# A change to a kernel

A Trainium2 kernel in raw Bass. Each change is traced through the code before it is run; then its result is given, and at the end why.

## The inputs

From the reference program:

~~~python
D_MODEL = 1024
BATCH = 1
SEQ = 256
DEPTH = 2
CHUNK = 64
N_A_LAYERS = max(1, DEPTH // 2)
N_B_LAYERS = DEPTH - N_A_LAYERS
N_HEADS = 16
HEAD_DIM = D_MODEL // N_HEADS
Q_BLOCK = 128
CONV_K = 31
N_EXPERTS = 16
N_GROUPS = 4
EXPERTS_PER_GROUP = N_EXPERTS // N_GROUPS
TOP_K = 2
D_EXPERT = D_MODEL
MOE_BLOCK = 256
ALPHA = (2.0 * DEPTH) ** 0.25
BETA = (8.0 * DEPTH) ** -0.25
LN_EPS = 1e-5
kernel_name = "yoco_conformer_fox_grouped_moe_deepnorm"
_drawn_inputs = setup_inputs
def setup_inputs(seed: int = 0) -> dict:
    key = jax.random.key(seed)
    ks = jax.random.split(key, 32)
    D, H, F, E = D_MODEL, N_HEADS, D_EXPERT, N_EXPERTS
    f32 = jnp.float32
    def nrm(i, shape, scale):
        return jax.random.normal(ks[i], shape, f32) * scale
    w_kvf = jnp.concatenate([
        nrm(20, (D, D), D ** -0.5),
        nrm(21, (D, D), BETA * D ** -0.5),
        nrm(22, (D, H), 0.1 * D ** -0.5)], axis=1)
    return {
        "x": nrm(0, (BATCH, SEQ, D), 1.0),
        "c": nrm(1, (BATCH, D), 1.0),
        "w_ada": nrm(2, (DEPTH, D, 6 * D), 0.1 * D ** -0.5),
        "b_ada": nrm(3, (DEPTH, 6 * D), 0.01),
        "ln_mix_g": 1.0 + nrm(4, (DEPTH, D), 0.02),
        "ln_mix_b": nrm(5, (DEPTH, D), 0.02),
        "ln_ffn_g": 1.0 + nrm(6, (DEPTH, D), 0.02),
        "ln_ffn_b": nrm(7, (DEPTH, D), 0.02),
        "w_pw1": nrm(8, (N_A_LAYERS, D, 2 * D), D ** -0.5),
        "b_pw1": nrm(9, (N_A_LAYERS, 2 * D), 0.01),
        "w_dw": nrm(10, (N_A_LAYERS, CONV_K, 1, D), CONV_K ** -0.5),
        "b_dw": nrm(11, (N_A_LAYERS, D), 0.01),
        "conv_ln_g": 1.0 + nrm(12, (N_A_LAYERS, D), 0.02),
        "conv_ln_b": nrm(13, (N_A_LAYERS, D), 0.02),
        "w_pw2": nrm(14, (N_A_LAYERS, D, D), BETA * D ** -0.5),
        "b_pw2": nrm(15, (N_A_LAYERS, D), 0.01),
        "w_ada_kv": nrm(16, (D, 2 * D), 0.1 * D ** -0.5),
        "b_ada_kv": nrm(17, (2 * D,), 0.01),
        "w_kvf": w_kvf,
        "b_f": 1.0 + 4.0 * jax.random.uniform(ks[23], (H,), f32),
        "w_q": nrm(24, (N_B_LAYERS, D, D), D ** -0.5),
        "w_o": nrm(25, (N_B_LAYERS, D, D), BETA * D ** -0.5),
        "router_w": nrm(26, (D, E), D ** -0.5),
        "router_b": nrm(27, (E,), 0.01),
        "w_gate": nrm(28, (DEPTH, E, D, F), D ** -0.5),
        "w_up": nrm(29, (DEPTH, E, D, F), D ** -0.5),
        "w_down": nrm(30, (DEPTH, E, F, D), BETA * F ** -0.5),
    }
def setup_inputs(seed=0):
    import zlib
    import numpy as np
    out = dict(_drawn_inputs(seed))
    spreads = {}
    factors = {'b_pw1': 3.617, 'conv_ln_g': 3.615, 'b_ada_kv': 4.046}
    for name, (base, spread) in spreads.items():
        noise = np.random.default_rng([zlib.crc32(name.encode()), seed]).standard_normal(out[name].shape)
        drawn = base * np.exp(spread * noise) if base else spread * noise
        out[name] = __import__('jax').numpy.asarray(drawn.astype(out[name].dtype))
    for name, factor in factors.items():
        out[name] = (out[name] * factor).astype(out[name].dtype)
    return out
~~~

## The kernel

This version passes the check below. Parts that the changes do not touch are left out, as marked.

~~~python
import collections
import math
from contextlib import ExitStack
import concourse.bass as bass
from concourse import mybir
F32 = mybir.dt.float32
I32 = mybir.dt.int32
ALU = mybir.AluOpType
ACT = mybir.ActivationFunctionType
AX = mybir.AxisListType
P = 128
BANK = 512
# ... lines 13 to 18 left out
def trunk_kernel(nc, x, c, w_ada, b_ada, ln_mix_g, ln_mix_b, ln_ffn_g, ln_ffn_b,
# ... lines 20 to 22 left out
    DEPTH, E, D, F = w_gate.shape
    SEQ = x.shape[1]
    TAPS = w_dw.shape[1]
    HEADS = b_f.shape[0]
# ... lines 27 to 29 left out
    KD = D // P
    KH = KD // 2
# ... lines 32 to 36 left out
    NC = QUART // P
    assert HALF == BANK and SLOTS * STRIPS == P
# ... lines 39 to 45 left out
    ADA_G = 4
# ... lines 47 to 50 left out
    L_PW2 = L_ADA0_G2 + ADA_G
    L_ADAKV = L_PW2 + 2
# ... lines 53 to 59 left out
    L_WO = L_ADA1_G2 + ADA_G
    L_MOE1 = L_WO + 2
# ... lines 62 to 64 left out
    home, earlier, due, opens = [], [], [], {}
    waiting, last_in, landings = collections.deque(range(RING)), {}, collections.Counter()
    for i in range(LOADS):
        l = next((l for l, first in enumerate((L_MOE0, L_MOE1)) if first <= i < first + 6 * E), None)
        if l is not None and i == (L_MOE0, L_MOE1)[l] + RING:
# ... lines 70 to 72 left out
        if l is None:
# ... lines 74 to 77 left out
        earlier.append(None if i in opens else last_in.get(s))
# ... lines 79 to 82 left out
        if index in BY_VECTOR:
# ... lines 84 to 95 left out
    pw1_cols = w_pw1[0].rearrange("(h p k) (v j f) -> j h p (k v) f", h=2, k=KH, v=2, f=PW1_F)
# ... lines 97 to 105 left out
    with ctx:
# ... lines 107 to 112 left out
        ring = sb("ring", [P, RING, KH * D])
        xs = sb("xs", [P, TT, D])
        hs = sb("hs", [P, TT, D])
        work = sb("work", [P, 7168 + KD * SEQ])
        hT = work[:, 7168:7168 + KD * SEQ].rearrange("p (k t) -> p k t", k=KD)
        rows = sb("rows", [P, BANK])
# ... lines 119 to 125 left out
        before = sb("before", [P, P])
# ... lines 127 to 184 left out
        assert at[0] <= 7168 + KD * SEQ - EXTRA * KH * D
        spare = work[:, 7168 + KD * SEQ - KH * D:7168 + KD * SEQ]
# ... lines 187 to 189 left out
        CV = part(KD * SEQ, to="p (k t) -> p k t", k=KD)
        colrows = part(D)
        brow = part(D)
        SG = part(2 * SEQ, to="p (b t) -> p b t", b=2)
        crstd = part(SEQ)
        taps4 = CV[:, KD - 1, :].rearrange("p (g k m) -> p g k m", g=4, k=KD)
        at[0] = 0
        KT = part(KD * SEQ, to="p (k t) -> p k t", k=KD)
        QT = part(KD * SEQ, to="p (k t) -> p k t", k=KD)
        V = part(TT * D, to="p (t d) -> p t d", t=TT)
        fparts = part(2 * SEQ, to="p (b t) -> p b t", b=2)
        part(2 * 2 * HEADS)
        fz, fe = (part(TT * HEADS, to="p (t h) -> p t h", t=TT) for _ in range(2))
        at[0] = 7168 - SEQ
        nfc = part(SEQ)
        hflat = hs[:, :, :].rearrange("p t d -> p (t d)")
        last_gain = hflat[:, 0:D]
        XT_all = xs[:, :, :].rearrange("p t d -> p (t d)")
        PAIRS = HEADS // 2
        PR = hflat[:, 0:4 * 3 * P].rearrange("p (b r n) -> p b r n", b=2, r=2)
# ... lines 210 to 215 stand in the diff
            return a.rearrange("p (t n) -> p t n", t=TT)
        rT = xs[:, :, :].rearrange("p t d -> p (t d)").rearrange("p (k t) -> p k t", k=KD)
        at[0] = 3 * KD * SEQ
        ltok = part(TT * HEADS, to="p (t h) -> p t h", t=TT)
        rmax, nmax, rsum, rinv = (part(2 * HEADS, to="p (i s) -> p i s", i=PAIRS) for _ in range(4))
        PRT = [hflat[:, 4 * 3 * P:5 * 3 * P], part(3 * P)]
        assert at[0] <= 7168 - SEQ
        PS = ctx.enter_context(nc.psum_tensor("PS", [P, 8, BANK], F32))
        B_GATE, B_UP, B_Y, B_M = 4, 5, 6, 7
        gate_ps, up_ps, X_ps, XT_ps = (PS[:, b, 0:QUART] for b in (4, 5, 6, 7))
        hhT_ps, y_ps, GWT_ps = (PS[:, b, QUART:2 * QUART] for b in (4, 7, 6))
        def sums(t, s):
            at = QUART * (STRIPS * t + s) if STRIPS == 2 else BANK * s + QUART * t
            return PS[:, at // BANK, at % BANK:at % BANK + QUART]
        landed = [[sem(f"landed{i}_{part}") for part in range(2)] for i in range(RING + EXTRA)]
        half_free = sem("half_free")
        expert_free = sem("expert_free")
        vector_free = sem("vector_free")
        consts = sem("consts")
# ... lines 235 to 268 left out
        ada_added = sem("ada_added")
        spread = sem("spread")
        spread_used = sem("spread_used")
# ... lines 272 to 287 left out
        z_ready = sem("z_ready")
# ... lines 289 to 357 left out
        o_copied = sem("o_copied")
# ... lines 359 to 366 left out
        def shifted(n):
            tile = hT[:, :, :].rearrange("p k t -> p (k t)")
            return tile[:, (n % SHIFTS) * SHIFTED:(n % SHIFTS + 1) * SHIFTED]
        def by_chunk(a):
            return a.rearrange("s (h p k) -> s h k p", h=2, k=KH)
        def sums_chunks(t, h):
            tile = PS[:, 2 * h:2 * h + 2, QUART * t:QUART * (t + 1)]
            return tile.rearrange("s b (p k) -> s b p k", k=KH)
        def hs_chunks(t, h):
            tile = hs[:, t, h * HALF:(h + 1) * HALF]
            return tile.rearrange("s (k b p) -> s b p k", b=2, k=KH)
        def chunks(tile, t):
            return tile[:, t, :].rearrange("s (h k p) -> s h k p", h=2, k=KH)
# ... lines 380 to 392 left out
        def _(sp):
            def load(index, source):
                if index in opens:
                    sp.wait_ge(logits_parted, 2 * opens[index] + 2)
                elif earlier[index] is not None:
# ... lines 398 to 400 left out
                for h in range(2):
                    if L_PW1 <= index < L_ADA0_G1:
                        to, of = where[:, h].rearrange("p (r f) -> p r f", f=PW1_F), source[h]
                    elif len(source.shape) == 3:
                        n = source.shape[1] // 2
                        to, of = where[:, h].rearrange("p (k f) -> p k f", k=n), source[:, n * h:n * (h + 1)]
                    else:
                        to, of = where[:, h].rearrange("p (c f) -> p c f", c=NC), source[:, h]
                    sp.dma_start(to, of).then_inc(landed[home[index]][h], 16)
# ... lines 410 to 425 left out
            load_pair(L_PW2, pw2_h)
# ... lines 427 to 434 left out
            load_pair(L_WO, wo_h)
            load_experts(L_MOE1, 1)
        @block.gpsimd
        def _(pool):
# ... lines 439 to 487 left out
            for h in range(2):
                pool.dma_start(rw[:, KH * h:KH * (h + 1), :],
                              router_w[HALF * h:HALF * (h + 1), :].rearrange("(p k) e -> p k e", p=P)).then_inc(router_in, 16)
            pool.dma_start(rbias[:, :], router_b.rearrange("(o e) -> o e", o=1).to_broadcast([P, E])).then_inc(router_in, 16)
            for h in range(2):
                pool.dma_start(wf[:, KH * h:KH * (h + 1), :],
# ... lines 494 to 526 left out
        def _(act):
# ... lines 528 to 534 left out
            for l in range(DEPTH):
                load_rows(BIAS_ROW + 12 * l, b_ada[l].rearrange("(r n) -> r n", n=BANK))
            load_rows(BIAS_KV, b_ada_kv.rearrange("(r n) -> r n", n=BANK))
            for n, w in enumerate((ln_mix_g, ln_mix_b, ln_ffn_g, ln_ffn_b)):
                for h in range(2):
                    load_rows(NORM_ROWS[h] + 2 * n, w[:, h * BANK:(h + 1) * BANK])
# ... lines 541 to 548 left out
            def copy_hT_by_tile(of, ready):
                act.wait_ge(acol_ready, ready)
                act.wait_ge(h_turned, 4 * turned[0] + 3)
                for k in range(KH):
                    last = act.activation(by_token_tile(hT[:, k, :]), token_tiles(k), ACT.Identity,
                                          bias=acol[:, of, 1, k:k + 1], scale=acol[:, of, 0, k:k + 1])
# ... lines 555 to 557 left out
            def copy_hT(scale, shift, ready=None):
                if ready is not None:
                    act.wait_ge(acol_ready, ready)
                for b in (0, 2):
                    act.wait_ge(h_turned, 4 * turned[0] + b + 1)
                    for k in (2 * b, 2 * b + 1):
                        last = act.activation(hT[:, k, :], PS[:, b, (k % 2) * SEQ:(k % 2 + 1) * SEQ], ACT.Identity,
                                              bias=shift[:, k:k + 1], scale=scale[:, k:k + 1])
                    last.then_inc(hT_by_act, 1)
                turned[0] += 1
            cols = [0]
            def copy_cols(bank, first, end):
                cols[0] += 1
                act.wait_ge(col_done, cols[0])
                act.activation(mcol[:, first:end, :, :].rearrange("p r v k -> p (r v k)").rearrange("p (r q j) -> p j q r", q=4, j=4),
                               PS[:, bank, :].rearrange("p (j q r) -> p j q r", j=4, q=4)[:, :, :, first:end],
                               ACT.Copy).then_inc(col_copied, 1)
            def keep_g2(l):
                act.wait_ge(g2_spread, l + 1)
                act.activation(g2b, PS[:, (7, 6)[l], BANK - QUART:BANK], ACT.Copy).then_inc(g2_kept, 1)
# ... lines 578 to 584 stand in the diff
                    norms[0] += 1
                    shifts[0] += 1
                    act.wait_ge(shift_ready, shifts[0])
                    act.activation(chunks(hs, t)[:, 1], by_chunk(xs[:, t, :])[:, 1], ACT.Identity, bias=negm[:, t:t + 1],
                                   scale=rstd[:, t:t + 1]).then_inc(n_half, 1)
                copy_cols(bank, first, end)
                keep_g2(l)
            def moe_root():
                for t in range(TT):
                    act.wait_ge(ln_var, norms[0] + 1)
                    act.activation(rstd[:, t:t + 1], mv[:, t, 1:2], ACT.Sqrt, bias=eps[:, 0:1]).then_inc(ln_sd, 1)
                    norms[0] += 1
                if norms[0] < 2 * TT * DEPTH:
                    shifts[0] += 1
                    act.wait_ge(shift_ready, shifts[0])
                    for t in range(TT):
                        act.activation(hs_chunks(t, 1), sums_chunks(t, 1), ACT.Identity, bias=negm[:, t:t + 1],
                                       scale=rstd[:, t:t + 1]).then_inc(n_half, 1)
            def moe(l):
                def residual_T(chunks_of, done):
# ... lines 605 to 607 left out
                    last.then_inc(done, 1)
                residual_T(range(2), rT_ready)
                act.wait_ge(logits_parted, 2 * l + 1)
                act.activation(parts[:, 0, :], PS[:, B_GATE, 0:SEQ], ACT.Copy).then_inc(parts_kept, 1)
# ... lines 612 to 615 left out
                def take_x(n):
                    act.wait_ge(X_summed, n + l)
                    act.activation(Xg, X_ps, ACT.Copy).then_inc(X_copied, 1)
                def hidden_of(n, j):
# ... lines 620 to 623 left out
                    act.activation(hhT_all[:, bass.ds(j * QUART, QUART)], hhT_ps, ACT.Copy).then_inc(hhT_kept, 1)
                def gated(n, j):
                    act.wait_ge(XT_copied, n + l)
                    act.activation(XT_all[:, bass.ds(j * QUART, QUART)], XT.rearrange("p c s -> p (c s)"), ACT.Copy).then_inc(XT_kept, 1)
# ... lines 628 to 630 left out
                def raised(n, j):
                    act.wait_ge(hh_turned, n)
                    act.activation(hhT_all[:, bass.ds(j * QUART, QUART)], hhT_ps, ACT.Copy).then_inc(hhT_kept, 1)
                def result_of(n, j):
                    act.wait_ge(hhT_kept, n + 1)
                    act.wait_ge(yb_copied, n)
                    act.activation(hhT.rearrange("p c s -> p (c s)"), hhT_all[:, bass.ds(j * QUART, QUART)],
                                   ACT.Copy).then_inc(hhT_copied, 1)
# ... lines 639 to 665 left out
            act.activation(colv[:, :, :], PS[:, 6, 0:KD * 40].rearrange("p (k r) -> p k r", r=40)[:, :, 0:NROWS],
                           ACT.Copy).then_inc(cols_copied, 1)
# ... lines 668 to 670 left out
            def copy_taps():
                act.wait_ge(taps_spread, 1)
                spread4 = PS[:, 7, 0:4 * 64].rearrange("p (g k m) -> p g k m", g=4, k=KD)
                act.activation(taps4[:, :, :, 0:FOURS - 1], spread4[:, :, :, 0:FOURS - 1], ACT.Copy).then_inc(taps_copied, 1)
                act.activation(taps4[0:96, :, :, FOURS - 1:FOURS], spread4[0:96, :, :, FOURS - 1:FOURS],
                               ACT.Copy).then_inc(taps_copied, 1)
            act.wait_ge(cols_copied, 1)
            for f in range(KD):
# ... lines 679 to 685 left out
                if f == 4:
                    act.wait_ge(lncol_done, 1)
                    norm_cols = PS[:, 5, 0:64].rearrange("p (j h v) -> p j h v", j=4, h=2)
                    act.activation(lncol[:, :, :].rearrange("p v (h j) -> p j h v", h=2), norm_cols, ACT.Copy)
                    act.activation(rescol[:, :, :].rearrange("p v (h j) -> p j h v", h=2), norm_cols[:, :, :, 0:4], ACT.Copy,
                                   scale=ALPHA).then_inc(lncol_in, 1)
            def take_shifted(n):
# ... lines 693 to 695 left out
                act.activation(shifted(n), PS[:, 5 + n % 3, 0:SHIFTED], ACT.Copy).then_inc(shift_copied, 1)
# ... lines 697 to 712 left out
            for k in range(KD):
                act.wait_ge(cnorm_ready, k + 1)
                act.activation(hT[:, k, :], CV[:, k, :], ACT.Silu, bias=colv[:, k, ROW_LNB:ROW_LNB + 1],
                               scale=colv[:, k, ROW_LNG:ROW_LNG + 1]).then_inc(z_ready, 1)
# ... lines 717 to 721 left out
            for b in range(4):
                act.wait_ge(k_done, 1)
                act.activation(KT[:, 2 * b:2 * b + 2, :], PS[:, b, :].rearrange("p (k t) -> p k t", k=2),
                               ACT.Copy).then_inc(k_copied, 1)
            copy_cols(1, 4, 5)
            for kk in range(2):
                act.wait_ge(f_parted, kk + 1)
                act.activation(fparts[:, kk, :], PS[:, 2 + kk, 0:SEQ], ACT.Copy).then_inc(f_kept, 1)
# ... lines 730 to 734 left out
            def take_q(i):
                act.wait_ge(q_done, i + 1)
                act.activation(QT[:, i, :], PS[:, (i + 1) % 2, SEQ:2 * SEQ], ACT.Copy,
# ... lines 738 to 749 left out
            def take_pT(i):
# ... lines 751 to 753 left out
                act.activation(PRT[1], PS[:, 3, 0:3 * P], ACT.Copy).then_inc(pT_copied, 1)
            def take_o(i):
                act.wait_ge(o_done, i + 1)
                act.activation(QT[:, i, :], PS[:, i % 2, 0:SEQ], ACT.Copy).then_inc(o_copied, 1)
            for i in range(2):
                take_q(i)
            for i in range(PAIRS + 2):
                if i < PAIRS:
                    probs(i)
                if 1 <= i < PAIRS - 1:
# ... lines 764 to 766 left out
                if 1 <= i <= PAIRS:
# ... lines 768 to 772 left out
            act.activation(last_gain, PS[:, 6:8, :].rearrange("p b n -> p (b n)"), ACT.Copy).then_inc(gain_kept, 1)
# ... lines 774 to 779 left out
        def _(pe):
            def quarter(index, k, n):
                return slot(index).rearrange("p (k f) -> p k f", k=n)[:, k, :]
            def arrived(index, part):
                pe.wait_ge(landed[home[index]][part], due[index])
# ... lines 785 to 790 left out
            def bias_rows(index, bank):
# ... lines 792 to 796 left out
                for q in range(4):
                    row = BIAS_KV + q if l is None else BIAS_ROW + 12 * l + 4 * g + q
                    of_one = q >= 2 if l is None else 2 * g + q // 2 in (1, 2, 4, 5)
                    from_row = (row_or_one if of_one else ident)[:, row:row + 1].to_broadcast([P, 32])
                    last = pe.matmul(PS[32 * q:32 * q + 32, bank, :], from_row, rows[:, :], start=(index in BY_VECTOR),
                                     stop=False, tile_position=(0, 32 * q), skip_group_check=True)
            def ada_load(index, j, bank):
                if j == (ADA_G - 1 if index == L_ADAKV else 2):
                    bias_rows(index, bank)
                for kk in range(2):
                    k = 2 * j + kk
                    arrived(index + j, kk)
                    for q in range(4):
                        last = pe.matmul(PS[32 * q:32 * q + 32, bank, :], cact[:, k:k + 1].to_broadcast([P, 32]),
                                         quarter(index + j, kk, 2)[:, q * BANK:(q + 1) * BANK],
                                         start=(k == 0), stop=(k == KD - 1), tile_position=(0, 32 * q),
                                         skip_group_check=True)
# ... lines 814 to 824 left out
            def spread_row(row, bank):
                n = spreads[0]
                if n >= 2:
                    pe.wait_ge(spread_used, n - 1)
                for i in range(2):
                    strip = slice(row(i) // 32 * 32, row(i) // 32 * 32 + 32)
                    last = pe.matmul(PS[:, bank + i, :], ident[strip, row(i):row(i) + 1].to_broadcast([32, P]), rows[strip, :],
                                     start=True, stop=True, tile_position=(strip.start, 0), skip_group_check=True)
# ... lines 833 to 836 left out
            def spread_g2(l):
                for q in range(STRIPS):
                    s, first, row = 2 + q // 2, QUART * (q % 2), 32 * (2 + q // 2) + 3 * l + 3
                    last = pe.matmul(PS[32 * q:32 * q + 32, (7, 6)[l], BANK - QUART:BANK],
                                     ident[32 * s:32 * s + 32, row:row + 1].to_broadcast([32, 32]),
                                     rows[32 * s:32 * s + 32, first:first + QUART], start=True, stop=True,
                                     tile_position=(32 * s, 32 * q), skip_group_check=True)
                last.then_inc(g2_spread, 1)
            def columns(bank):
                for j in range(4):
                    last = pe.transpose(PS[:, bank, P * j:P * (j + 1)], rows[:, j:BANK:4], ident[:, :])
# ... lines 848 to 850 left out
            def spread_mod(l, v, bank):
                spread_row(lambda i: 32 * (2 * (v % 2) + i) + 1 + 3 * l + v // 2, bank)
# ... lines 853 to 855 left out
            def turn_h(chunk, norms=None):
                for t in range(TT):
                    if norms is not None:
# ... lines 859 to 867 left out
            def turn_by_tile(norms, t):
                pe.wait_ge(h_ready, TT * (norms - 1) + t + 1)
                pe.wait_ge(n_half, TT * (norms - 1) + t + 1)
                for k in range(KD):
                    last = pe.transpose(PS[:, k // KH * 2 + t, k % KH * P:(k % KH + 1) * P], hs[:, t, k * P:(k + 1) * P],
                                        ident[:, :])
                    if k % KH == KH - 1:
# ... lines 875 to 877 left out
            def turn_n(norms):
                turn_h(lambda t, k: hs[:, t, k * P:(k + 1) * P], norms)
            def h_there(k):
                by = (hT_by_act, hT_by_dve)[k // 2 % 2]
                pe.wait_ge(by, 2 * hs_turned[0] - 1 + k // KH)
            def all_h_there():
                h_there(KD - 3)
                h_there(KD - 1)
            def project(index, banks, done, chunk_ready=None, moving=hT, between=None, begun=False):
                for h in range(2):
                    if h == 1 and between is not None:
                        between()
                    for kk in range(KH):
                        k = KH * h + kk
                        if kk % 2 == 0:
                            arrived(index + h, kk // 2)
                        if chunk_ready is not None:
                            pe.wait_ge(chunk_ready, k + 1)
                        for t in range(TT):
                            for q in range(2):
                                last = pe.matmul(PS[:, banks + 2 * t + q, :], moving[:, k, t * P:(t + 1) * P],
                                                 quarter(index + h, kk, KH)[:, q * BANK:(q + 1) * BANK],
                                                 start=(k == 0 and not begun), stop=(k == KD - 1), skip_group_check=True)
                                if k == t == q == 0:
                                    behind(last)
                    if h == 0:
# ... lines 904 to 922 stand in the diff
                                last.then_inc(half_free, 1)
# ... lines 924 to 932 stand in the diff
                    last = pe.matmul(PS[32 * q:32 * q + 32, 7, :], ones[:, 0:32], acc_g2[:, q * BANK:(q + 1) * BANK],
                                     start=False, stop=True, tile_position=(0, 32 * q), skip_group_check=True)
                    if q == 0:
                        behind(last)
                last.then_inc(ada_done, 1)
                turn_by_tile(2 * l + 1, 0)
                pe.wait_ge(ada_added, adas[0])
                columns(5)
                spread_g2(l)
                turn_by_tile(2 * l + 1, 1)
            def project_T(index, banks, done, between=()):
                for h in range(2):
                    for kk in range(KH):
                        k = KH * h + kk
                        if kk % 2 == 0:
                            arrived(index + h, kk // 2)
                        for f in range(KD):
                            last = pe.matmul(PS[:, banks + f // 2, (f % 2) * SEQ:(f % 2 + 1) * SEQ],
                                             quarter(index + h, kk, KH)[:, f * P:(f + 1) * P], hT[:, k, :],
                                             start=(k == 0 and f % 2 == 0), stop=(k == KD - 1),
                                             skip_group_check=True)
# ... lines 954 to 959 left out
                last.then_inc(done, 1)
                owed[0] = 1
            def moe(index, l):
                pe.wait_ge(router_in, ROUTER)
                all_h_there()
                for kk in range(2):
                    for q in range(4):
                        last = pe.matmul(PS[32 * q:32 * q + 32, (B_GATE, B_M)[kk], 0:SEQ],
                                         rw[:, 2 * q:2 * q + 2, :].rearrange("p k e -> p (k e)"), hT[:, 2 * q + kk, :],
                                         start=True, stop=True, tile_position=(0, 32 * q), skip_group_check=True)
                    last.then_inc(logits_parted, 1)
                pe.matmul(PS[:, B_UP, 2 * E:(2 + TT) * E].rearrange("p (t e) -> p t e", t=TT), ones[0:1, :],
                          rbias[0:1, :].unsqueeze(1).to_broadcast([1, TT, E]), start=True, stop=False, skip_group_check=True)
                pe.wait_ge(parts_kept, l + 1)
                pe.wait_ge(parts_copied, l + 1)
                for t in range(TT):
                    for kk in range(2):
                        last = pe.matmul(PS[:, B_UP, 2 * E + t * E:2 * E + (t + 1) * E],
                                         parts[:, kk, t * P:(t + 1) * P], lane[:, kk * E:(kk + 1) * E],
                                         start=False, stop=(kk == 1), skip_group_check=True)
                last.then_inc(logits_done, 1)
                def residual():
                    pe.wait_ge(rT_ready, 2 * (l + 1))
                    for t in range(TT):
                        for k in range(KD):
                            for half in range(2):
                                of = slice(64 * half, 64 * half + 64)
                                bank, at = 2 * (k // KH) + half, QUART * t + k % KH
                                pe.matmul(PS[:, bank, at:at + QUART - 3:KH], rT[of, k, t * P:(t + 1) * P], ident[of, of],
                                          start=(t == 0 and k % KH == 0), stop=True, tile_position=(64 * half, 0),
                                          skip_group_check=True)
# ... lines 991 to 1001 left out
                def sum_x(n):
                    pe.wait_ge(G_built, n + 2 * l)
                    for t in range(TT):
                        for q in range(STRIPS):
                            last = pe.matmul(X_ps[SLOTS * q:SLOTS * (q + 1), :], G[:, t, :],
                                             hs[:, t, q * QUART:(q + 1) * QUART], start=(t == 0),
                                             stop=(t == TT - 1), tile_position=(0, SLOTS * q),
                                             skip_group_check=True)
# ... lines 1010 to 1017 left out
                def strips(load, h, rows, dst, signal):
                    for kk in range(KH):
                        if kk % 2 == 0:
                            arrived(load + h, kk // 2)
                        q, cc = divmod(KH * h + kk, NC)
                        for s in range(STRIPS):
                            last = pe.matmul(dst[SLOTS * s:SLOTS * (s + 1), :], rows[:, cc, SLOTS * q:SLOTS * (q + 1)],
                                             quarter(load + h, kk, KH)[:, QUART * s:QUART * (s + 1)],
                                             start=(h == 0 and kk == 0), stop=(h == 1 and kk == KH - 1),
                                             tile_position=(0, SLOTS * s), skip_group_check=True)
# ... lines 1028 to 1040 left out
                def combine(n, closes=False):
                    pe.wait_ge(yb_copied, n)
                    pe.wait_ge(GWT_copied, n)
                    for t in range(TT):
                        for s in range(STRIPS):
                            last = pe.matmul(sums(t, s),
# ... lines 1047 to 1049 left out
                                      skip_group_check=True)
# ... lines 1051 to 1129 left out
            turn_h(lambda t, k: by_chunk(xs[:, t, :])[:, k // KH, k % KH, :])
# ... lines 1131 to 1140 left out
            for f in range(KD):
                if f == 2:
                    pe.wait_ge(cols_copied, 1)
                    for q in range(4):
                        for s in range(4):
                            of_shift = colv[:, :, s:TAPS:4]
                            last = pe.matmul(PS[32 * s:32 * s + 32, 7, 64 * q:64 * (q + 1)].rearrange("p (k m) -> p k m", k=KD)[:, :, 0:of_shift.shape[2]],
                                             ident[:, 32 * q:32 * q + 32], of_shift, start=True, stop=True,
                                             tile_position=(0, 32 * s), skip_group_check=True)
                    last.then_inc(taps_spread, 1)
                if f == 3:
                    for j in range(4):
                        of_norms = ident[:, :].rearrange("p (q r) -> p q r", q=4)[:, 2:4, NORM_ROW % 32:NORM_ROW % 32 + 8]
                        last = pe.matmul(PS[:, 5, 16 * j:16 * (j + 1)].rearrange("p (h v) -> p h v", h=2), rows[:, j:BANK:4],
                                         of_norms, start=True, stop=True, skip_group_check=True)
# ... lines 1156 to 1161 left out
                for g in range(2):
                    for k in range(KD):
                        if f % 2 == g == 0 and k % KH == 0:
                            arrived(L_PW1 + f // 2, k // KH)
                        if f == g == 0 and k % 2 == 0:
                            h_there(k)
                        last = pe.matmul(PS[:, f % 4, g * SEQ:(g + 1) * SEQ],
                                         tile[:, k, g, (f % 2) * P:(f % 2 + 1) * P],
                                         hT[:, k, :], start=(k == 0), stop=(k == KD - 1), skip_group_check=True)
# ... lines 1171 to 1176 left out
            def shift_u(i):
                f = CONV_PE[i]
                pe.wait_ge(u_ready, f + 1)
                for q in range(4):
# ... lines 1181 to 1183 left out
                    for s in range(4):
                        last = pe.matmul(PS[32 * s:32 * s + 32, 5 + n % 3, 0:SHIFTED], ident[:, 32 * q:32 * q + 32],
                                         U[:, f, s:s + SHIFTED], start=True, stop=True, tile_position=(0, 32 * s),
                                         skip_group_check=True)
# ... lines 1188 to 1190 left out
            def conv_fours(i):
# ... lines 1192 to 1194 left out
                for m in range(FOURS):
                    for q in range(4):
                        last = pe.matmul(PS[32 * q:32 * q + 32, f % 4, 0:SEQ], stacks(i)[:, q, m, :],
                                         shifted(4 * i + q)[:, 4 * m:4 * m + SEQ], start=(m == 0), stop=(m == FOURS - 1),
                                         tile_position=(0, 32 * q), skip_group_check=True)
# ... lines 1200 to 1207 left out
                ada_load(L_ADA0_G1, j, 4)
            BY_DVE = KD - len(CONV_PE)
            order = list(range(BY_DVE - 2)) + list(CONV_PE) + list(range(BY_DVE - 2, BY_DVE))
            for i, k in enumerate(order):
                if k in CONV_PE:
                    pe.wait_ge(conv_stacked, CONV_PE.index(k) + 1)
                else:
                    pe.wait_ge(conv_summed, k + 1)
                last = pe.matmul(PS[:, 7, 0:SEQ], ones[:, :], CV[:, k, :], start=(i == 0), stop=(i == KD - 1))
            last.then_inc(mean_done, 1)
            pe.wait_ge(brow_in, 16 * 4)
            for t in range(TT):
                for q in range(2):
                    r = 32 * (2 * t + q)
                    pe.matmul(PS[:, 2 * q + t, :], ones[r:r + 1, :], brow[r:r + 1, q * BANK:(q + 1) * BANK],
                              start=True, stop=False, skip_group_check=True)
            for k in range(KD):
                pe.wait_ge(sq_ready, k + 1)
                last = pe.matmul(PS[:, 6, 0:SEQ], ones[:, :], hflat[:, k * SEQ:(k + 1) * SEQ],
                                 start=(k == 0), stop=(k == KD - 1))
# ... lines 1228 to 1234 stand in the diff
            for j in range(ADA_G - 1):
                ada_load(L_ADA1_G1, j, 6)
            turn_n(2)
            ada_load(L_ADA1_G1, ADA_G - 1, 6)
            all_h_there()
            def ffn_rows():
                pe.wait_ge(ada_added, 5)
                spread_ln(2, 0, 6)
                spread_ln(3, 0, 4)
            def sum_acc():
                pe.wait_ge(k_copied, 4)
                pe.wait_ge(acc_ready, 2)
                bias_rows(L_ADA1_G0, 0)
                for q in range(4):
                    last = pe.matmul(PS[32 * q:32 * q + 32, 0, :], ones[:, 0:32], acc[:, q * BANK:(q + 1) * BANK],
                                     start=False, stop=True, tile_position=(0, 32 * q), skip_group_check=True)
                last.then_inc(ada_done, 1)
            project_T(L_WK, 0, k_done, between=(ffn_rows,))
            pe.wait_ge(spread_used, 3)
# ... lines 1254 to 1256 left out
            for kk in range(2):
                for q in range(4):
                    last = pe.matmul(PS[32 * q:32 * q + 32, 2 + kk, 0:SEQ], wf[:, 2 * q:2 * q + 2, :].rearrange("p k e -> p (k e)"),
                                     hT[:, 2 * q + kk, :], start=True, stop=True, tile_position=(0, 32 * q),
                                     skip_group_check=True)
# ... lines 1262 to 1272 left out
            def query(i):
                if i >= 5:
                    pe.wait_ge(o_copied, i - 4)
                for k in range(KD):
                    if i == 0 and k % 2 == 0:
                        arrived(L_WQ + k // KH, k % KH // 2)
# ... lines 1279 to 1282 left out
                    last = pe.matmul(PS[:, (i + 1) % 2, SEQ:2 * SEQ],
                                     quarter(L_WQ + k // KH, k % KH, KH)[:, i * P:(i + 1) * P], hT[:, k, :],
                                     start=(k == 0), stop=(k == KD - 1), skip_group_check=True)
                    if i == PAIRS - 1 and k == KH - 1:
                        last.then_inc(half_free, 1)
                last.then_inc(q_done, 1)
                if i == PAIRS - 1:
# ... lines 1290 to 1292 left out
            for r in (0, HD):
                pe.matmul(PS[r:r + HEADS, 3, 0:P], ltok[:, 0, :], upto[:, :], start=True, stop=True,
                          tile_position=(0, r), skip_group_check=True)
                pe.matmul(PS[r:r + HEADS, 3, P:2 * P], ltok[:, 0, :], ones[:, :], start=True, stop=False,
                          tile_position=(0, r), skip_group_check=True)
                last = pe.matmul(PS[r:r + HEADS, 3, P:2 * P], ltok[:, 1, :], upto[:, :], start=False, stop=True,
                                 tile_position=(0, r), skip_group_check=True)
# ... lines 1300 to 1303 left out
            def scores(i):
# ... lines 1305 to 1307 left out
                for t in range(TT):
                    o, n = (0, P)[t], (t + 1) * P
                    for r in range(2):
                        h = slice(HD * r, HD * r + HD)
                        pe.matmul(PS[:, 4 + 2 * (i % 2) + r, o:o + n], QT[h, i, t * P:(t + 1) * P], KT[h, i, 0:n],
                                  start=True, stop=False, tile_position=(HD * r, 0), skip_group_check=True)
                    for r in range(2):
                        h = slice(HD * r, HD * r + HD)
                        one = HD * r + 2 * i + r
                        last = pe.matmul(PS[:, 4 + 2 * (i % 2) + r, o:o + n], ident[h, one:one + 1].to_broadcast([HD, P]),
                                         nfc[h, 0:n], start=False, stop=True, tile_position=(HD * r, 0),
                                         skip_group_check=True)
                last.then_inc(s_done, 1)
            def turn_probs(i):
                pe.wait_ge(p_ready, i + 1)
                if i >= 1:
                    pe.wait_ge(pT_copied, 2 * i)
                for r in range(2):
                    for n in range(3):
                        last = pe.transpose(PS[:, 2 + r, n * P:(n + 1) * P], PR[:, i % 2, r, n * P:(n + 1) * P], ident[:, :])
                        if r == n == 0:
                            behind(last)
                last.then_inc(p_turned, 1)
            def weigh(i):
                pe.wait_ge(pT_copied, 2 * i + 2)
                pe.wait_ge(q_copied, min(i + 4, PAIRS))
                if i >= 2:
                    pe.wait_ge(o_copied, i - 1)
                for k in range(TT):
                    for r in range(2):
                        h = 2 * i + r
                        last = pe.matmul(PS[HD * r:HD * r + HD, i % 2, k * P:SEQ], V[:, k, h * HD:(h + 1) * HD],
# ... lines 1340 to 1345 stand in the diff
                if 1 <= i < PAIRS - 1:
                    query(i + 1)
                if 1 <= i <= PAIRS:
# ... lines 1349 to 1356 stand in the diff
            spread_ln(3, 1, 4)
        @block.vector
        def _(dve):
            chain = [0]
            def link(ins):
                chain[0] += 1
                ins.then_inc(dchain, 1)
                dve.wait_ge(dchain, chain[0])
            turned, adas, spreads, norms = [0], [0], [0], [0]
            def copy_hT(scale, shift, ready=None):
                if ready is not None:
                    dve.wait_ge(acol_ready, ready)
                for b in (1, 3):
                    dve.wait_ge(h_turned, 4 * turned[0] + b + 1)
                    for k in (2 * b, 2 * b + 1):
                        last = dve.tensor_scalar(hT[:, k, :], PS[:, b, (k % 2) * SEQ:(k % 2 + 1) * SEQ],
                                                 scale[:, k:k + 1], shift[:, k:k + 1], ALU.mult, ALU.add)
                    last.then_inc(hT_by_dve, 1)
                turned[0] += 1
            def copy_hT_by_tile(of, ready):
                dve.wait_ge(acol_ready, ready)
                dve.wait_ge(h_turned, 4 * turned[0] + 4)
                for k in range(KH, KD):
                    last = dve.tensor_scalar(by_token_tile(hT[:, k, :]), token_tiles(k),
                                             acol[:, of, 0, k:k + 1], acol[:, of, 1, k:k + 1], ALU.mult, ALU.add)
# ... lines 1382 to 1391 left out
            def lane_sums(index, into, done, before_it=0):
                freed = frees(index) - 1
                made = [0, 0]
                for k in range(KD):
# ... lines 1396 to 1399 left out
                    for h in range(2):
                        part_of = slice(h * 2 * BANK, (h + 1) * 2 * BANK)
# ... lines 1402 to 1407 left out
                        if k == KD - 1:
                            last.then_inc(done, 1)
# ... lines 1410 to 1416 left out
                dve.wait_ge(done, before_it + 2)
                dve.sem_inc(vector_free, 1)
            def spread_banks(b):
                dve.wait_ge(spread, spreads[0] + 1)
                spreads[0] += 1
                return PS[:, b:b + 2, :].rearrange("p b n -> p (b n)")
            def with_row(bank, dst, src, op, done=None):
                row = spread_banks(bank)
                for t in range(TT):
                    last = dve.tensor_tensor(dst(t), src(t), row if done is not None else by_chunk(row), op)
                    if done is not None:
                        last.then_inc(done, 1)
                if done is None:
                    last.then_inc(spread_used, 1)
                    dve.wait_ge(spread_used, spreads[0])
            def keep_x(banks):
                x_of = lambda t: by_chunk(xs[:, t, :])
                with_row(banks[0], x_of, lambda t: chunks(hs, t), ALU.mult)
                with_row(banks[1], x_of, x_of, ALU.add)
            def close_mixer(l, index, ada_next):
                lane_sums(index, acc_g2, acc_g2_ready, 2 * l)
                spreads[0] += 1
                dve.wait_ge(spread_used, spreads[0])
# ... lines 1440 to 1446 stand in the diff
                def variance(t):
                    dve.bn_aggr(mv[:, t, :], stats[:, t, 0:2, :].rearrange("p q s -> p (q s)")).then_inc(ln_var, 1)
                def normalise(t):
                    dve.wait_ge(ln_sd, norms[0] + t + 1)
                    link(dve.reciprocal(rstd[:, t:t + 1], rstd[:, t:t + 1]))
                    dve.scalar_tensor_tensor(out=negm[:, t:t + 1], in0=mv[:, t, 0:1], scalar=-1.0, in1=rstd[:, t:t + 1],
                                             op0=ALU.mult, op1=ALU.mult).then_inc(shift_ready, 1)
                    dve.tensor_scalar(chunks(hs, t)[:, 0], by_chunk(xs[:, t, :])[:, 0], mv[:, t, 0:1], rstd[:, t:t + 1],
                                      ALU.subtract, ALU.mult).then_inc(h_ready, 1)
                piece(0, 0)
                link(piece(0, 1))
                variance(0)
                piece(1, 0)
                normalise(0)
                link(piece(1, 1))
                variance(1)
                add_ada(*ada_next)
                normalise(1)
                norms[0] += 2
            def close_moe(l, done=None):
# ... lines 1467 to 1470 left out
                link(last)
# ... lines 1472 to 1475 left out
                link(dve.reciprocal(rstd[:, :], rstd[:, :]))
                if done is None:
# ... lines 1478 to 1486 left out
                for t in range(TT):
                    link(dve.scalar_tensor_tensor(out=xs[:, t, :].rearrange("p (b n) -> p b n", b=STRIPS),
# ... lines 1489 to 1491 left out
                    dve.scalar_tensor_tensor(out=xs[:, t, :], in0=xs[:, t, :], scalar=rstd[:, t:t + 1], in1=offset,
                                             op0=ALU.mult, op1=ALU.add).then_inc(done, 1)
            def wins(result, values, rows, op):
# ... lines 1495 to 1497 left out
                link(dve.tensor_tensor(r_beats[:, 0:rows], mine, others, ALU.subtract))
                link(dve.tensor_tensor(r_beats[:, 0:rows], r_beats[:, 0:rows],
                                       beaten_by[:, :, :].unsqueeze(1).to_broadcast([P, rows, n, n]), ALU.is_gt))
                link(dve.tensor_reduce(result, r_beats[:, 0:rows], AX.X, op))
            def moe(l):
# ... lines 1503 to 1515 left out
                link(dve.tensor_reduce(r_s[:, :], lg, AX.X, ALU.max))
# ... lines 1517 to 1523 left out
                link(dve.scalar_tensor_tensor(out=wg, in0=r_rk[:, :, :], scalar=PER - 1.0, in1=eg, op0=ALU.is_ge, op1=ALU.mult))
                link(dve.tensor_reduce(r_gs[:, :, :].rearrange("p t g -> p (t g)"), wg, AX.X, ALU.add))
# ... lines 1526 to 1530 left out
                link(dve.tensor_tensor(r_over[:, :, :], PS[:, B_M, 0:E].unsqueeze(2).to_broadcast([P, E, SEQ // SLOTS]),
                                       limits[:, :].unsqueeze(1).to_broadcast([P, E, SEQ // SLOTS]), ALU.is_gt))
                link(dve.tensor_reduce(r_n[:, :], r_over[:, :, :], AX.X, ALU.add))
                dve.tensor_copy(blocks_i[:, :], r_n[0:1, :]).then_inc(counted, 1)
                link(dve.tensor_tensor(r_before[:, :, :], ahead[:, :, :],
                                       r_n[:, :].unsqueeze(1).to_broadcast([P, E, E]), ALU.mult))
                link(dve.tensor_reduce(r_start[:, :], r_before[:, :, :], AX.X, ALU.add))
                dve.wait_ge(pos_done, l + 1)
                dve.wait_ge(sel_ready, l + 1)
                link(dve.scalar_tensor_tensor(out=r_pos[:, :, :],
# ... lines 1541 to 1543 left out
                link(dve.tensor_tensor(r_pos[:, :, :], r_pos[:, :, :], r_sel[:, :, :], ALU.mult))
# ... lines 1545 to 1618 left out
                link(dve.tensor_tensor(wg, wg, gb, ALU.mult))
                link(dve.tensor_reduce(r_s[:, :], r_w[:, :, :], AX.X, ALU.add))
                link(dve.reciprocal(r_s[:, :], r_s[:, :]))
                link(dve.tensor_tensor(r_wn[:, :, 0:E], r_w[:, :, :], r_s[:, :].unsqueeze(2).to_broadcast([P, TT, E]), ALU.mult))
# ... lines 1623 to 1664 left out
            link(dve.memset(U[:, :, PAD + SEQ:PAD + SEQ + 1], 0.0))
# ... lines 1666 to 1673 left out
            for step, f, *taps in DVE_STEPS:
# ... lines 1675 to 1703 left out
                for i in range(count):
                    for fc, j0 in zip(f, first):
# ... lines 1706 to 1710 left out
                        else:
                            dve.wait_ge(dchain, tap_done[fc])
                            ins = dve.scalar_tensor_tensor(out=CV[:, fc, :], in0=U[:, fc, j:j + SEQ],
# ... lines 1714 to 1729 left out
            link(dve.reciprocal(crstd, crstd))
# ... lines 1731 to 1742 left out
            for t in range(TT):
                for q in range(2):
                    dve.wait_ge(v_done, 1)
                    dve.tensor_copy(V[:, t, q * BANK:(q + 1) * BANK], PS[:, 4 + 2 * t + q, :]).then_inc(v_copied, 1)
# ... lines 1747 to 1749 left out
            link(dve.tensor_tensor(fz, PS[:, 7, 0:TT * HEADS].rearrange("p (t h) -> p t h", t=TT),
                                   bf[:, :].unsqueeze(1).to_broadcast([P, TT, HEADS]), ALU.add))
            link(dve.tensor_scalar(fe, fz, -1.0, None, ALU.mult))
# ... lines 1753 to 1761 left out
            def row_max(i):
# ... lines 1763 to 1769 left out
                link(last)
                dve.tensor_scalar(nmax[:, i, :], rmax[:, i, :], -1.0, None, ALU.mult).then_inc(nmax_ready, 1)
            def shares(i):
                dve.wait_ge(exp_done, i + 1)
                link(dve.reciprocal(rinv[:, i, :], rsum[:, i, :]))
# ... lines 1775 to 1784 left out
            for i in range(PAIRS + 1):
                if i < PAIRS:
# ... lines 1787 to 1814 left out
~~~

## The check

Each version is built for the chip and then run in the instruction-level simulator with its race detector on. The run must end, and the outputs must be finite and agree with the reference within bounds. A version can fail by a data race, a semaphore race, a deadlock, NaN or inf, wrong values, a read of memory that it has not written, or a refusal by the build. The simulator fills memory that was never written with NaN and refuses most reads of bytes that still belong to an earlier tile.

## Change 1, to the kernel above

~~~diff
--- before.py
+++ after.py
@@ -210,6 +210,9 @@
         acc = QT.rearrange("p k t -> p (k t)")
         acc_g2 = work[:, 0:4 * BANK]
         g1_row = colrows
+        G1_BANK = (4, 6)
+        def y_bank(l, t, q):
+            return 4 if (l, t, q) == (1, 0, 0) else 2 * q + t
         def token_tiles(k):
             return PS[:, k // KH * 2:k // KH * 2 + 2, k % KH * P:(k % KH + 1) * P]
         def by_token_tile(a):
@@ -578,7 +581,7 @@
             norms, shifts = [0], [0]
             def mixer_root(l, bank, first, end):
                 act.wait_ge(spread, (1, 4)[l])
-                act.activation(g1_row, PS[:, 4:6, :].rearrange("p b n -> p (b n)"), ACT.Copy).then_inc(spread_used, 1)
+                act.activation(g1_row, PS[:, G1_BANK[l]:G1_BANK[l] + 2, :].rearrange("p b n -> p (b n)"), ACT.Copy).then_inc(spread_used, 1)
                 for t in range(TT):
                     act.wait_ge(ln_var, norms[0] + 1)
                     act.activation(rstd[:, t:t + 1], mv[:, t, 1:2], ACT.Sqrt, bias=eps[:, 0:1]).then_inc(ln_sd, 1)
@@ -904,19 +907,20 @@
                         last.then_inc(half_free, 1)
                 last.then_inc(done, 1)
                 owed[0] = 1
-            def project_pieces(index, l, moving, chunk_ready=None, begun=False):
+            def product(index, l, moving, chunk_ready, t, q, k):
+                h, kk = divmod(k, KH)
+                if t == q == 0:
+                    if kk % 2 == 0:
+                        arrived(index + h, kk // 2)
+                    pe.wait_ge(chunk_ready, k + 1)
+                return pe.matmul(PS[:, y_bank(l, t, q), :], moving[:, k, t * P:(t + 1) * P],
+                                 quarter(index + h, kk, KH)[:, q * BANK:(q + 1) * BANK],
+                                 start=(k == 0 and l == 1), stop=(k == KD - 1), skip_group_check=True)
+            def project_pieces(index, l, moving, chunk_ready, done=0):
                 for t in range(TT):
                     for q in range(2):
-                        for k in range(KD):
-                            h, kk = divmod(k, KH)
-                            if t == q == 0:
-                                if kk % 2 == 0:
-                                    arrived(index + h, kk // 2)
-                                if chunk_ready is not None:
-                                    pe.wait_ge(chunk_ready, k + 1)
-                            last = pe.matmul(PS[:, 2 * q + t, :], moving[:, k, t * P:(t + 1) * P],
-                                             quarter(index + h, kk, KH)[:, q * BANK:(q + 1) * BANK],
-                                             start=(k == 0 and not begun), stop=(k == KD - 1), skip_group_check=True)
+                        for k in range(done if t == q == 0 else 0, KD):
+                            last = product(index, l, moving, chunk_ready, t, q, k)
                             if k == t == q == 0:
                                 behind(last)
                             if t == q == 1 and k == KH - 1:
@@ -924,9 +928,10 @@
                         last.then_inc(y_ready, 1)
                         if t == q == 0:
                             pe.wait_ge(ada_added, (2, 6)[l])
-                            spread_mod(l, 2, 4)
+                            spread_mod(l, 2, G1_BANK[l])
                 owed[0] = 1
             def close_mixer(index, l):
+                pe.wait_ge(spread_used, (1, 4)[l])
                 bias_rows(index, 7)
                 pe.wait_ge(acc_g2_ready, 2 * (l + 1))
                 for q in range(4):
@@ -1228,7 +1233,7 @@
             last.then_inc(var_done, 1)
             for j in range(2, ADA_G):
                 ada_load(L_ADA0_G1, j, 4)
-            project_pieces(L_PW2, 0, hT, chunk_ready=z_ready, begun=True)
+            project_pieces(L_PW2, 0, hT, z_ready)
             close_mixer(L_ADA0_G2, 0)
             ada_load(L_ADAKV, 0, 6)
             moe(L_MOE0, 0)
@@ -1340,6 +1345,7 @@
                                          PRT[r][:, 2 * k * P:(2 + k) * P], start=(k == 0), stop=True,
                                          tile_position=(0, HD * r), skip_group_check=True)
                 last.then_inc(o_done, 1)
+            EARLY = PAIRS - 3
             for i in range(PAIRS + 2):
                 if i < PAIRS:
                     scores(i)
@@ -1349,8 +1355,9 @@
                     turn_probs(i - 1)
                 if i >= 2:
                     weigh(i - 2)
-            pe.wait_ge(o_copied, PAIRS)
-            project_pieces(L_WO, 1, QT)
+                for k in {PAIRS - 1: range(EARLY), PAIRS: range(EARLY, EARLY + 1)}.get(i, ()):
+                    product(L_WO, 1, QT, o_copied, 0, 0, k)
+            project_pieces(L_WO, 1, QT, o_copied, done=EARLY + 1)
             close_mixer(L_ADA1_G2, 1)
             moe(L_MOE1, 1)
             spread_ln(2, 1, 6)
@@ -1440,7 +1447,7 @@
                 def piece(t, q):
                     of = slice(q * BANK, (q + 1) * BANK)
                     dve.wait_ge(y_ready, 4 * l + 2 * t + q + 1)
-                    link(dve.tensor_tensor(hs[:, t, of], PS[:, 2 * q + t, :], g1_row[:, of], ALU.mult))
+                    link(dve.tensor_tensor(hs[:, t, of], PS[:, y_bank(l, t, q), :], g1_row[:, of], ALU.mult))
                     link(dve.scalar_tensor_tensor(out=xs[:, t, of], in0=xs[:, t, of], scalar=ALPHA, in1=hs[:, t, of],
                                                   op0=ALU.mult, op1=ALU.add))
                     return dve.bn_stats(stats[:, t, q, :], xs[:, t, of])
~~~

### Trace

1. Hunks in order.
 - Helpers: `G1_BANK = (4, 6)`, and `y_bank`, which gives bank 4 for (l,t,q)=(1,0,0) and 2q+t otherwise.
 - ACT `mixer_root`: layer 1 reads g1 from banks 6 and 7 instead of 4 and 5.
 - PE `product` is split out of `project_pieces`; `begun` is replaced by `l`, and `done` is added.
 - `spread_mod` goes to `G1_BANK[l]`.
 - `close_mixer` gains `pe.wait_ge(spread_used, (1, 4)[l])`.
 - The layer 0 call is reworded.
 - The attention loop issues early products into bank 4; the wait `o_copied, PAIRS` is removed.
 - DVE `piece` reads `y_bank`.

2. Is layer 0 unchanged? y_bank(0,t,q)=2q+t, so banks 0, 2, 1, 3 as before. `start=(k == 0 and l == 1)` is False for l=0, matching the old `begun=True`; the bias matmuls on `brow` opened those banks with `start=True`. `done=0` runs k=0..7 for every piece, and `behind(last)` still meets k==t==q==0. `half_free` at t==q==1, k==3 stays. The arithmetic is identical. The added wait, spread_used>=1, needs ACT's first instruction in `mixer_root`, which waits only for `spread` 1. PE raises that inside `spread_mod`, before pieces (0,1), (1,0) and (1,1), so there is no cycle.

3. Early loop trips for layer 1. PAIRS=16/2=8, so EARLY=5. At i=0..6 the dict gives (). At i=7 it gives k=0..4, at i=8 it gives k=5, and at i=9 nothing. `done=EARLY + 1`=6, so `project_pieces` runs k=6,7 for (0,0) and 0..7 for the others. Every k is summed once; `start` is set at k=0 only and `stop` at k=7 only.

4. Is bank 4 free at i=7? `scores` writes bank `4 + 2 * (i % 2) + r`: i=6 writes banks 4 and 5, i=7 writes 6 and 7. The last use of bank 4 is therefore pair 6, read by row_max(6) and probs(6). Before the first early product, PE runs `turn_probs(6)`, with `pe.wait_ge(p_ready, i + 1)` = 7. The probabilities come from `shares`, which waits `exp_done, i + 1`; exp needs `nmax_ready`, which follows the row max. Exact read lines are omitted, but a normalised probability cannot exist before its scores were read. Both reads of bank 4 precede the write.

5. Does anything disturb bank 4 while its group is open from i=7 to piece (0,0)? Per the Trainium skill's PSUM page, a second start in the same bank and quadrant would clear the bits. Between lie turn_probs(7) in banks 2 and 3, weigh(6) in bank 0 and weigh(7) in bank 1. Scores and queries are over: query(7) ran at i=6. Nothing else starts in bank 4. The row-tiled score matmuls of i=7 are in banks 6 and 7, so row tiles do not meet there either.

6. Does each product read a finished QT chunk? `take_o(i)` writes `QT[:, i, :]` and increments `o_copied`; ACT is the only printed incrementer. `product` waits `o_copied, k + 1` for t=q=0: 1..5 at i=7, 6 at i=8, then 7 and 8 in `project_pieces`. Later pieces issue after the wait for 8 on the same PE queue, so the deleted `o_copied, PAIRS` wait is replaced in time for banks 1, 2 and 3. Bank 1's last reader is take_o(7), covered by 8. Banks 2 and 3 are covered by weigh(7)'s `pT_copied, 2 * i + 2` = 16.

7. Can those waits deadlock? At i=7 PE needs o_copied 5, that is take_o(4). It needs o_done 5, from weigh(4) at PE's i=6. ACT's loop runs PAIRS+2 trips like PE's, so take_o(4) falls at ACT trip 6; its exact line (764 to 766) is omitted. At i=8 PE needs take_o(5), whose o_done 6 came from weigh(5) at i=7. ACT trip 7 first needs scores(7) and turn_probs(5), both already issued at PE trip 7. No cycle appears.

8. Can `arrived(L_WO + h, ...)`, now inside the loop, block? k=0 and 2 await L_WO, k=4 awaits L_WO+1. These loads wait for freed ring slots. ADA1_G2 is freed by DVE's `lane_sums` in `close_mixer`, after DVE's attention loop, which needs turn_probs(7) at i=8. Reuse of an ADA1_G2 slot by WO would therefore hang. L_WO = L_ADA1_G2+4, so this would need a very short ring. RING and the slot rule are omitted. A slot is 4×1024×4 = 16 KiB, and the queue holds RING slots; the exact answer cannot be read. WQ's own last half is given at query(7), i=6, with the owed one passed by `behind` in `turn_probs(5)`. So nothing owed by WQ is outstanding.

9. `behind` in `project_pieces` at layer 1 never fires, since (0,0) starts at k=6. Is an increment lost? It would be if something were owed. The attention debt set after query(7) is paid by the `if r == n == 0: behind(last)` in turn_probs at i=6. Later attention instructions printed set no debt, so none is lost; `owed[0] = 1` follows at the end as before.

10. Spread for layer 1 into banks 6 and 7. It is issued after k=7 of (0,0), so after turn_probs(7), whose p_ready 8 orders the reads of scores(7). The older spread_ln(2,0,6) was drained by `pe.wait_ge(spread_used, 3)`. The ADA1_G1 sums in bank 6 were added by the `ada_added` 5 wait in `ffn_rows`. The two strips of the spread use row tiles 0 and 32 but go to separate banks. ACT reads `PS[:, 6:8]` after `spread` 4, same pair of banks.

11. Bank 7 is next written by `bias_rows(index, 7)` in `close_mixer`, which would race ACT's read of g1. The new wait, spread_used>=4, stands just before it. Count 3 was already awaited, and the fifth spread has not been issued, so 4 is ACT's alone. `spread_g2(1)` writes bank 6 later, behind the same wait. `columns(5)` touches a bank last used by pair 6.

12. DVE reads y in bank 4 after `y_ready` 5. The next bank 4 write is the router logits of `moe`, behind `all_h_there()`, which depends on the normalised hs. `turn_by_tile` on banks 0 and 2 waits for h_ready and n_half; bank 0's last read was take_o(6), awaited. g1_row is written after spread 4 as previously, so its overlap with work is not earlier. Operands keep their kinds: fp32 matmul to one bank, VectorE with one PSUM input.

13. Weighing. The riskiest new access is the first early product's write to bank 4 while attention runs; `pe.wait_ge(p_ready, i + 1)` in turn_probs(6) closes it. The g1/bias clash in bank 7 is closed by the new spread_used wait. What remains is the early wait for W_o on unseen ring lines, a possible hang that seems unlikely. The forecast is a pass.

Verdict before the run: it passes the check (chance of passing: 87 in 100).

### Result

The version passed the check. It also gave the right result on a Trainium2 chip.

## Why change 1 passed

A near version failed with a data race:

~~~text
PsumBankConflict: PSUM bank conflict (core 0): PE WRITE(PS) and the earlier Activation READ(PS) both use PSUM bank 7, partitions 0-31, and nothing orders them: the earlier instruction is Activation instruction #271 and engine PE is only synchronized with Activation instructions through #270.
Prior Instruction I-2945 : ACT Activation wait:S[spread]>=4 out=[dt.float32@work_set+4344:[[9216, 128], [1, 1024]]] in=[dt.float32@PS_set+3072:[[4096, 128], [1, 1024]], 0, 1, 0] func=ActivationFunctionType.Copy  update:S[spread_used]++1
[cut]
~~~

From that version to this one:

~~~diff
--- before.py
+++ after.py
@@ -932,4 +932,5 @@
                 owed[0] = 1
             def close_mixer(index, l):
+                pe.wait_ge(spread_used, (1, 4)[l])
                 bias_rows(index, 7)
                 pe.wait_ge(acc_g2_ready, 2 * (l + 1))
~~~

The change moves layer 1's g1 row from banks 4 and 5 to `G1_BANK[1]` = 6, so it fills banks 6 and 7. Bank 7 is also where `close_mixer` opens its sums with `bias_rows(index, 7)`. ScalarE copies the row out with `PS[:, G1_BANK[l]:G1_BANK[l] + 2, :]` and then raises `spread_used`. The added `pe.wait_ge(spread_used, (1, 4)[l])`, placed directly before `bias_rows(index, 7)`, makes TensorE await that copy.

The near version lacks only this line. Its message names the prior instruction: an Activation with `wait:S[spread]>=4` that raises `spread_used`, reading bank 7, with TensorE writing partitions 0-31 of that bank and synchronised only through Activation #270. The TensorE write is likely the q=0 matmul of `bias_rows`; the printed part of the message gives no id for it.

The rule comes from the message, and the Trainium skill's PSUM page agrees: engines must be kept apart by bank and quadrant, and the hardware does not arbitrate.

The early products in bank 4 hold because `turn_probs(6)` awaits `p_ready` 7 first and each product awaits `o_copied` k+1.

The trace in hindsight. Step 11 decided it: it named the clash of `bias_rows` with the g1 read in bank 7 and the wait that closes it.

Step 8 is not shown false, but is a guess, in "with the owed one passed by `behind` in `turn_probs(5)`. So nothing owed by WQ is outstanding". At trip 6 query(7) precedes turn_probs(5), but whether a debt is set there rests on left-out lines. What query(7) is printed to give, at `k == KH - 1`, is the first half of W_q, not the last.

Step 9 is likewise a guess in "The attention debt set after query(7)". It does name the right place where a debt would be paid: `if r == n == 0: behind(last)` at i=6.

Steps 4, 7 and 8 rested on left-out lines. The pass settles the doubt of step 8 for this schedule: the early waits for W_o do not hang.

To carry over. When a change moves a PSUM result to other banks, find the next TensorE write to each new bank and check that it awaits the other engine's read. Here one of the g1 row's two new banks was opened again by `bias_rows`, and only a new wait on the reader's semaphore ordered it.
